# A change to a kernel

A Trainium2 kernel in raw Bass. Each change is traced through the code before it is run; then its result is given, and at the end why.

## The inputs

From the reference program:

~~~python
D_MODEL = 1024
BATCH = 1
SEQ = 256
DEPTH = 1
SSD_EXPAND = 2
D_INNER = SSD_EXPAND * D_MODEL
SSD_HEAD_DIM = 64
SSD_HEADS = D_INNER // SSD_HEAD_DIM
SSD_GROUPS = 8
SSD_STATE = 128
SSD_CONV = 5
SSD_CHUNK = 128
CONV_DIM = D_INNER + 2 * SSD_GROUPS * SSD_STATE
ATTN_HEAD_DIM = 64
ATTN_Q_HEADS = D_MODEL // ATTN_HEAD_DIM
ATTN_KV_HEADS = 4
ATTN_WIDTH = ATTN_Q_HEADS * ATTN_HEAD_DIM
KV_WIDTH = ATTN_KV_HEADS * ATTN_HEAD_DIM
WINDOW = 128
BLOCK = 128
N_BUCKETS = 32
MAX_DISTANCE = 128
D_FF = 4 * D_MODEL
EPS = 1e-6
IN_SPLITS = (D_INNER, CONV_DIM, 2 * SSD_HEADS, ATTN_WIDTH, KV_WIDTH, KV_WIDTH, 2 * D_MODEL)
N_IN = sum(IN_SPLITS)
GRID_W = 64
N_HEADS = 8
HEAD_DIM = 64
ATTN_WIDTH_2 = N_HEADS * HEAD_DIM
CONV_WIDTH = D_MODEL // 2
CONV_K = 3
WIN_ROWS_MAX = 8
WIN_COLS = 16
Q_COL_BLOCK = 16
KEY_COL_SPAN = 32
D_FF_2 = 4 * D_MODEL
NEG_INF = -1e30
PROJ_SPLITS = [ATTN_WIDTH_2, ATTN_WIDTH_2, ATTN_WIDTH_2, CONV_WIDTH, CONV_WIDTH, CONV_WIDTH, D_MODEL]
def setup_inputs(seed=0):
    out = dict(first_inputs(seed))
    for name, value in second_inputs(seed + 1).items():
        if name != "x":
            out[name + "_2"] = value
    return out
def setup_inputs(seed=0):
    import zlib
    import numpy as np
    out = dict(_drawn_inputs(seed))
    spreads = {}
    factors = {'attn_sink': 8.0,
     'norm1_g_2': 4.884,
     'q_norm_g_2': 64.0,
     'k_norm_g_2': 64.0,
     'norm2_g_2': 35.408,
     'rpb_2': 8.0}
    for name, (base, spread) in spreads.items():
        noise = np.random.default_rng([zlib.crc32(name.encode()), seed]).standard_normal(out[name].shape)
        drawn = base * np.exp(spread * noise) if base else spread * noise
        out[name] = __import__('jax').numpy.asarray(drawn.astype(out[name].dtype))
    for name, factor in factors.items():
        out[name] = (out[name] * factor).astype(out[name].dtype)
    return out
~~~

## The kernel

This version passes the check below. Parts that the changes do not touch are left out, as marked.

~~~python
from contextlib import ExitStack
import concourse.bass as bass
from concourse import mybir
F32 = mybir.dt.float32
F32R = mybir.dt.float32r
ALU = mybir.AluOpType
ACT = mybir.ActivationFunctionType
AX_X = mybir.AxisListType.X
P = 128
TOK = 256
RT = TOK // P
D = 1024
EPS = 1e-6
NEG = -1e30
D_INNER = 2048
HEADS = 32
GROUPS = 8
PER_GROUP = HEADS // GROUPS
# ... lines 19 to 25 left out
HD = 64
# ... lines 27 to 63 left out
PARAMS = [
    ("ident", P), ("flip", P), ("tri", 4 * P), ("gain", 32), ("ssd_gain", 16), ("conv_w", 5 * 32), ("conv_b", 32),
# ... lines 66 to 72 left out
STRETCHES = [
    ("q", S_Q, "feat", 4), ("kv", S_KV, "kv", 2), ("dt", S_DT, "dt", 1), ("xbc", S_XBC, "feat", 16),
# ... lines 75 to 94 left out
def build(nc, w_stream, w_dt, x_in, params_in, table_in, onehot_in, gate_bias_in, post_in, rpb_in,
# ... lines 96 to 98 left out
    with ctx:
# ... lines 100 to 109 left out
        ident = param("ident")
# ... lines 111 to 127 left out
        a_pos = scratch("a_pos", [P, 2 * HEADS])
        neg_sink = scratch("neg_sink", [P, Q_HEADS])
        dt = scratch("dt", [P, RT, 2 * HEADS])
        adt = scratch("adt", [P, RT, 2 * HEADS])
        sums = scratch("sums", [P, 4, HEADS])
# ... lines 133 to 143 left out
        ot_hi = at("ot_hi", [P, 8, TOK], 100352, F32R)
# ... lines 145 to 147 left out
        bc = at("bc", [P, 16, TOK], 116736)
        btok = at("btok", [P, RT, 1024], 133120)
        conv_in = [at(f"conv_in{i}", [P, 4, XROW], 141376 + 8256 * i) for i in range(2)]
        conv_acc = [at(f"conv_acc{i}", [P, 4, TOK], 141376 + 8256 * i + 4160) for i in range(2)]
        xtok = at("xtok", [P, RT, D_INNER], 159584)
        dtw = at("dtw", [P, 6, RT, 2 * HEADS], 159584)
# ... lines 154 to 158 left out
        logit1 = [at(f"logit1_{i}", [P, 4, TOK], 116736 + 4096 * i) for i in range(2)]
        prob_t1 = [at(f"prob_t1_{i}", [P, RT, 4, P], 124928 + 4096 * i) for i in range(2)]
# ... lines 161 to 185 left out
        logit2 = [at(f"logit2_{i}", [P, 4, TOK], 161856 + 4096 * i) for i in range(2)]
        prob_t2 = [at(f"prob_t2_{i}", [P, RT, 4, P], 170048 + 4096 * i) for i in range(2)]
# ... lines 188 to 191 left out
        ps = ctx.enter_context(nc.psum_tensor("ps", [P, 8, 512], F32))
# ... lines 193 to 206 left out
        negmax_ready, exp_ready, prob_ready, ot_hi_ready = (
            sem("negmax_ready"), sem("exp_ready"), sem("prob_ready"), sem("ot_hi_ready"))
        conv_tap0, conv_tapped, conv_silu = sem("conv_tap0"), sem("conv_tapped"), sem("conv_silu")
# ... lines 210 to 224 left out
        def ready(eng, key):
            eng.wait_ge(*where[key][2])
        def emptied(eng, key):
            eng.wait_ge(drained[where[key][0]], where[key][1] + 1)
        def drain_of(key):
            return drained[where[key][0]], 1
# ... lines 231 to 234 left out
        def _(pe):
            def claim(key, b):
                if uses[b]:
                    pe.wait_ge(drained[b], uses[b])
                where[key] = [b, uses[b], None]
                uses[b] += 1
# ... lines 241 to 252 left out
            gathered = {"ao": (ot_hi, ot_lo), "so": (yt_hi, yt_lo), "wo": (ht_hi, ht_lo),
# ... lines 254 to 256 left out
            def stream(s):
                name, form, chunk, part, opens, closes = slots[s]
                hi, lo = w_hi[s % SPLIT_RING], w_lo[s % SPLIT_RING]
                pe.wait_ge(lo_ready, s + 1)
                if form == "acc":
                    a_hi, a_lo = gathered[name]
                    for n in range(2):
                        for r in range(RT):
                            b = 2 * n + r
                            if opens:
                                claim((name, n, r), b)
                            for kt in range(2):
                                k = 2 * part + kt
                                cols = slice(kt * 1024 + n * 512, kt * 1024 + n * 512 + 512)
                                ins = three(ps[:, b, :], a_hi[:, k, r * P:r * P + P],
                                            a_lo[:, k, r * P:r * P + P], hi[:, cols], lo[:, cols],
                                            False, opens and kt == 0, closes and kt == 1)
                            if closes and b < 3:
                                ins.then_inc(*fill_of((name, n, r)))
                    ins.then_inc(piece_done, 1)
                    if closes:
                        where[(name, 1, 1)][2] = (piece_done, s + 1)
                    return
                if form == "dt":
                    b = 2 * pair[0]
                    claim("dt", b)
# ... lines 283 to 292 left out
                for half in range(2):
                    b = 2 * pair[0] + half
                    key = (name, chunk, half)
                    if opens:
                        claim(key, b)
# ... lines 298 to 307 left out
                    for i, (o, tokens, cols, still) in enumerate(regions):
                        for kt in range(4):
                            k = 4 * part + kt
                            c = slice(kt * 512 + cols.start, kt * 512 + cols.stop)
                            ins = three(o, ht_hi[:, k, tokens], ht_lo[:, k, tokens], hi[:, c], lo[:, c],
                                        still, opens and i == 0 and kt == 0, closes and kt == 3)
                    if half == 1:
                        ins.then_inc(piece_done, 1)
                        if closes:
                            where[key][2] = (piece_done, s + 1)
                    elif closes:
                        ins.then_inc(*fill_of(key))
                if closes:
                    pair[0] ^= 1
            def turn_pairs(name, source, count, first=0):
                for j in range(first, first + count):
                    key = (name, j)
                    b = 4 + j % 4
                    claim(key, b)
                    for i in range(2):
                        for r in range(RT):
                            f = (2 * j + i) * P
                            ins = pe.transpose(ps[:, b, i * TOK + r * P:i * TOK + r * P + P],
                                               source[:, r, f:f + P], ident)
# ... lines 332 to 335 left out
            def mix_turn(j):
                src = gates if j == 0 else gates2
                for q in range(4):
                    if q % 2 == 0:
                        pe.wait_ge(mixed_ready, 4 * j + 2 * (q // 2 + 1))
                    turn_pairs(f"mix{j}", src, 1, q)
            def scores(name, a, q_tile, k_tile, rows, n=4):
                for h in range(4):
                    if h % 2 == 0:
                        key = (name + "s", a, h // 2)
                        claim(key, 4 + h // 2)
                    qa, ka, rs = q_tile(h), k_tile(h), rows(h)
                    r = a // (4 if name == "a1" else 2)
                    ins = pe.matmul(ps[:, 4 + h // 2, (h % 2) * TOK:(h % 2) * TOK + TOK],
                                    qa[rs, (1 - r) * P:(1 - r) * P + P], ka[rs, :], start=True, stop=True)
                    if h % 2:
                        ins.then_inc(*fill_of(key))
            def prob_turn(name, a, half, logit):
# ... lines 354 to 364 stand in the diff
                g = a % 4
                e = g % 2
                claim(("a1o", a), 7)
                emptied(pe, ("a1p", a, 1))
                for jt in range(RT):
                    ins = pe.matmul(ps[e * HD:e * HD + HD, 7, :], v_tok[:, jt, g * HD:g * HD + HD],
                                    prob_t1[a % 2][:, jt], start=jt == 0, stop=jt == 1)
                ins.then_inc(*fill_of(("a1o", a)))
            def values2(a):
                claim(("a2o", a), 7)
                emptied(pe, ("a2p", a, 1))
                for place, h in enumerate(HEAD_ORDER):
                    head = 4 * (a % 2) + h
                    e = h % 2
                    for jt in range(RT):
                        ins = pe.matmul(ps[e * HD:e * HD + HD, 7, (h // 2) * P:(h // 2) * P + P],
                                        v2[:, jt, head * HD:head * HD + HD],
                                        prob_t2[a % 2][:, jt, place], start=jt == 0, stop=jt == 1)
                ins.then_inc(*fill_of(("a2o", a)))
            def conv_turn(c):
# ... lines 385 to 395 stand in the diff
                pe.wait_ge(adt_ready, 1)
                for i, (m, c, d) in enumerate(((1, 0, 1), (0, 1, 0), (3, 1, 1), (2, 0, 0))):
                    ins = pe.matmul(ps[:, 7, i * HEADS:i * HEADS + HEADS], tri[:, m],
                                    adt[:, c, d * HEADS:d * HEADS + HEADS], start=True, stop=True)
                ins.then_inc(*fill_of("sums"))
            def ssd_diagonal(g):
                claim(("y", g), 4)
                pe.wait_ge(decay_scaled, 4 * (g + 1))
                for c in range(RT):
                    for h in range(PER_GROUP):
                        o = c * GW + h * HD
                        f = g * GW + h * HD
                        for d in range(2):
                            ins = pe.matmul(ps[:, 4, o:o + HD], decay[2 * c + d][:, h, :],
                                            xtok[:, c, f:f + HD], start=d == 0, stop=d == 1)
                ins.then_inc(*fill_of(("y", g)))
                claim(("state", g), 7)
                pe.wait_ge(x_state_ready, 2 * (g + 1))
                for i in range(RT):
                    ins = pe.matmul(ps[:, 7, i * GW:i * GW + GW], btok[:, 1 - i, g * P:g * P + P],
                                    x_state[:, i, :], start=True, stop=True)
                ins.then_inc(*fill_of(("state", g)))
            def ssd_decay(g, u):
                i = 4 * g + u
                claim(("decay", i), 5 + u % 2)
# ... lines 421 to 423 left out
            def ssd_cb(g):
                claim(("cb", g), 7)
                for c in range(RT):
                    ins = pe.matmul(ps[:, 7, c * P:c * P + P], bc[:, g, c * P:c * P + P],
                                    bc[:, 8 + g, c * P:c * P + P], start=True, stop=True)
                ins.then_inc(*fill_of(("cb", g)))
            def ssd_across(g):
                emptied(pe, ("state", g))
                claim(("off", g), 7)
                for i in range(RT):
                    ins = pe.matmul(ps[:, 7, i * GW:i * GW + GW], bc[:, 8 + g, i * P:i * P + P],
# ... lines 435 to 439 left out
            claim("rel", 0)
# ... lines 441 to 443 left out
            for s in range(SLOTS):
                name, form, chunk, part, opens, closes = slots[s]
                if name == "q" and chunk == 0:
                    emptied(pe, ("norm0", 2 * part)), emptied(pe, ("norm0", 2 * part + 1))
                if name == "mi" and chunk == 0:
# ... lines 449 to 451 left out
                if name == "mi2" and chunk == 0:
                    emptied(pe, ("norm3", 2 * part)), emptied(pe, ("norm3", 2 * part + 1))
                if name == "ao" and opens:
                    emptied(pe, ("a1o", 7))
# ... lines 456 to 458 left out
                    emptied(pe, ("mix0", part))
                if name == "wo2":
                    emptied(pe, ("mix1", part))
                if name in ("mo", "mo2"):
                    pe.wait_ge(ff_ready, part + 1 + (16 if name == "mo2" else 0))
                if name == "ab2" and opens:
                    emptied(pe, ("a2o", 3))
# ... lines 466 to 477 stand in the diff
                    if s == 7:
                        for c in range(2):
                            for h in range(2):
                                emptied(pe, ("q", c, h))
# ... lines 482 to 491 stand in the diff
                    if s == 25:
                        pe.wait_ge(conv_silu, 8)
                    ssd_decay(s - 25, 0)
                    ssd_decay(s - 25, 1)
                    ssd_cb(s - 25)
                    ssd_decay(s - 25, 2)
                    ssd_decay(s - 25, 3)
                if 0 <= s - 26 < GROUPS:
                    ssd_across(s - 26)
                if 36 <= s < 40:
                    for j in range(2 * (s - 36), 2 * (s - 36) + 2):
                        pe.wait_ge(y_normed, j + 1)
                        turn_pairs("yt", xtok, 1, j)
                if s == S_WO - 1:
                    mix_turn(0)
                if s == S_MI - 1:
                    norm_turn(1)
                if s == S_Q2 - 1:
                    norm_turn(2)
# ... lines 511 to 522 stand in the diff
                        for j in range(4):
                            emptied(pe, ("qk", j))
                        emptied(pe, ("v2", 0, 0)), emptied(pe, ("v2", 0, 1))
# ... lines 526 to 531 stand in the diff
                    norm_turn(3)
        piece_of = []
        n = 0
        for s in range(SLOTS):
            piece_of.append(None if s == S_DT else n)
            n += s != S_DT
        @block.sync
        def _(sp):
# ... lines 540 to 559 left out
        def _(act):
# ... lines 561 to 565 left out
            def split_hi(s):
# ... lines 567 to 569 left out
                act.activation(w_hi[s % SPLIT_RING][:, 0:width(s)], raw[s % RAW_RING][:, 0:width(s)],
                               ACT.Copy).then_inc(hi_ready, 1)
# ... lines 572 to 588 left out
            def turned_hi_gain(name, j, dest, column):
                ready(act, (name, j))
                for i in range(2):
                    ins = act.activation(dest[:, 2 * j + i, :],
                                         ps[:, bank((name, j)), i * TOK:i * TOK + TOK],
                                         ACT.Copy, scale=column(2 * j + i))
                ins.then_inc(turned_hi, 1)
            def mix_hi(j):
                for q in range(4):
                    ready(act, (f"mix{j}", q))
                    act.activation(ht_hi[:, 2 * q:2 * q + 2, :],
                                   ps[:, bank((f"mix{j}", q)), :].rearrange("p (a b) -> p a b", a=2),
                                   ACT.Copy).then_inc(turned_hi, 1)
            def post_squares(name):
                for n in range(2):
                    for r in range(RT):
                        ready(act, (name, n, r))
                        act.activation(hn[:, r, n * 512:n * 512 + 512], ps[:, 2 * n + r, :], ACT.Square,
                                       accum_out=ssq[:, 2 * n + r:2 * n + r + 1]).then_inc(ssq_ready, 1)
            def exps(a, logit, first, sink):
                act.wait_ge(negmax_ready, first + a + 1)
                k = a % 2
                for h in range(4):
                    ins = act.activation(logit[k][:, h, :], logit[k][:, h, :], ACT.Exp,
                                         bias=soft[:, k, 1, h:h + 1], accum_out=soft[:, k, 3, h:h + 1])
                if sink:
                    ins = act.activation(soft[:, k, 4, :], soft[:, k, 2, :], ACT.Exp)
                ins.then_inc(exp_ready, 1)
            def prob_out(name, a, half, prob_t):
# ... lines 618 to 624 stand in the diff
                for half in range(2):
                    key = (name, c, half)
                    ready(act, key)
                    if c or name == "mi2":
                        act.wait_ge(ff_ready, 2 * first - 1 + half)
                    act.activation(ff_tmp[half][:, :], ps[:, bank(key), :], ACT.Relu).then_inc(*drain_of(key))
                for half in range(2):
                    act.wait_ge(square_ready, 2 * first + half + 1)
                    act.activation(ff_hi[:, 4 * c + 2 * half:4 * c + 2 * half + 2, :],
                                   ff_tmp[half][:, :].rearrange("p (a b) -> p a b", a=2),
                                   ACT.Copy).then_inc(ff_hi_ready, 1)
# ... lines 636 to 638 left out
            act.activation(a_pos[:, :], param("a_log"), ACT.Exp).then_inc(a_ready, 1)
            ready(act, "rel")
            act.activation(rel_row[:, :], ps[0:Q_HEADS, 0, :], ACT.Copy).then_inc(*drain_of("rel"))
# ... lines 642 to 645 left out
            for s in range(SLOTS):
                if s + AHEAD < SLOTS:
                    split_hi(s + AHEAD)
                name, form, chunk, part, opens, closes = slots[s]
                if name == "q" and closes:
                    for half in range(2):
                        ready(act, ("q", chunk, half))
                        f = 4 * chunk + 2 * half
                        act.activation(q_t[:, f:f + 2, ::-1],
                                       ps[:, bank(("q", chunk, half)), :].rearrange("p (a b) -> p a b", a=2),
                                       ACT.Copy).then_inc(*drain_of(("q", chunk, half)))
                if name == "kv" and closes:
                    for half, dest in enumerate((k_t, v_tok)):
                        ready(act, ("kv", 0, half))
                        act.activation(dest[:, :, :],
                                       ps[:, bank(("kv", 0, half)), :].rearrange("p (a b) -> p a b", a=2),
                                       ACT.Copy).then_inc(*drain_of(("kv", 0, half)))
# ... lines 663 to 686 stand in the diff
                    if c == 0:
                        act.wait_ge(pads_zero, 1)
                    if c >= 2:
                        act.wait_ge(conv_tapped, 4 * (c - 1))
                        if c - 2 < 4:
                            ready(act, ("turn", c - 2, 1))
                    for half in range(2):
                        key = ("xbc", c, half)
                        ready(act, key)
                        act.activation(conv_in[k][:, 2 * half:2 * half + 2, PAD:PAD + TOK],
                                       ps[:, bank(key), :].rearrange("p (a b) -> p a b", a=2),
                                       ACT.Copy).then_inc(*drain_of(key))
                    for i in range(4):
                        if i % 2 == 0:
                            emptied(act, ("xbc", c, i // 2))
                        f = 4 * c + i
                        act.activation(conv_acc[k][:, i, :], conv_in[k][:, i, PAD:PAD + TOK], ACT.Identity,
                                       scale=conv_w[:, 2, f:f + 1], bias=conv_b[:, f:f + 1]).then_inc(conv_tap0, 1)
                if s >= 11 and (s - 11) % 2 == 0 and (s - 11) // 2 < 6:
                    c = (s - 11) // 2
                    ready(act, ("turn", c, 0))
                    if c == 0:
# ... lines 709 to 722 stand in the diff
                        ready(act, key)
                        act.activation(zg[:, r, chunk * 512:chunk * 512 + 512], ps[:, bank(key), :],
                                       ACT.Silu).then_inc(*drain_of(key))
                if 0 <= s - 26 < GROUPS:
                    key = ("state", s - 26)
                    ready(act, key)
                    act.activation(state[:, :, :], ps[:, 7, :].rearrange("p (a b) -> p a b", a=2),
                                   ACT.Copy).then_inc(*drain_of(key))
                if 0 <= s - 25 < GROUPS:
                    for u in range(4):
                        key = ("decay", 4 * (s - 25) + u)
                        ready(act, key)
                        act.activation(decay[u][:, :, :],
                                       ps[:, 5 + u % 2, :].rearrange("p (h l) -> p h l", h=4),
                                       ACT.Exp).then_inc(*drain_of(key))
                if 0 <= s - 27 < GROUPS:
                    g = s - 27
                    act.wait_ge(gated, g + 1)
                    for c in range(RT):
                        if g or c:
                            act.wait_ge(gsq_ready, 2 * g + c)
                        act.activation(junk[:, :], xtok[:, c, g * GW:g * GW + GW], ACT.Square,
# ... lines 745 to 765 left out
                if name in ("mi", "mi2") and closes:
                    feed_forward(name, chunk)
# ... lines 768 to 774 left out
                if name in ("q2", "k2") and closes:
                    part_of = 0 if name == "q2" else 1
                    for r in range(RT):
                        key = (name, 0, r)
                        ready(act, key)
                        link(act.activation(qk2[:, r, part_of * 512:part_of * 512 + 512],
                                            ps[:, bank(key), :], ACT.Copy))
                        if part_of or r:
                            act.wait_ge(hsum_ready, 2 * part_of + r)
                        act.activation(ff_tmp[0][:, :], ps[:, bank(key), :],
                                       ACT.Square).then_inc(*drain_of(key))
# ... lines 786 to 788 left out
                if name == "v2" and closes:
                    for r in range(RT):
                        ready(act, ("v2", 0, r))
                        act.activation(v2[:, r, :], ps[:, bank(("v2", 0, r)), :],
                                       ACT.Copy).then_inc(*drain_of(("v2", 0, r)))
                if s == 93:
                    for j in range(4):
                        key = ("qk", j)
                        ready(act, key)
# ... lines 798 to 806 stand in the diff
                    ready(act, ("a2o", a))
# ... lines 808 to 815 stand in the diff
                        key = (name, 0, half)
                        ready(act, key)
                        act.activation(dest[:, 2 * half:2 * half + 2, :],
                                       ps[:, bank(key), :].rearrange("p (a b) -> p a b", a=2),
                                       ACT.Copy).then_inc(*drain_of(key))
                if s == S_CH2 + 2:
                    emptied(act, ("ch2", 0, 0)), emptied(act, ("ch2", 0, 1))
                    for i in range(4):
                        act.activation(acc2[:, i, :], z2[:, i, 1:1 + TOK], ACT.Copy,
                                       scale=conv_w2[:, 1, i:i + 1]).then_inc(tap2_ready, 1)
                if s == S_CH2 + 4:
                    act.wait_ge(conv2_ready, 1)
                    act.activation(co_hi[:, :, :], acc2[:, :, :], ACT.Copy).then_inc(co_hi_ready, 1)
                if name == "g2" and closes:
                    for r in range(RT):
                        key = ("g2", chunk, r)
                        ready(act, key)
                        if chunk == 0 and r == 0:
                            act.wait_ge(prob_ready, 12)
                        act.activation(gates2[:, r, chunk * 512:chunk * 512 + 512], ps[:, bank(key), :],
                                       ACT.Sigmoid).then_inc(*drain_of(key))
# ... lines 837 to 844 left out
        def _(dve):
# ... lines 846 to 867 left out
            def norm(source, dest=hn):
                root_of(2, False)
                for r in range(RT):
                    dve.tensor_scalar(dest[:, r, :], source[:, r, :], rstd[:, r:r + 1], None,
                                      ALU.mult).then_inc(hn_ready, 1)
            def turned_lo_gain(name, j, hi, lo, column):
# ... lines 874 to 880 left out
                ins.then_inc(*drain_of((name, j)))
            def mix_lo(j):
                for q in range(4):
# ... lines 884 to 886 left out
                    dve.tensor_tensor(ht_lo[:, 2 * q:2 * q + 2, :],
                                      ps[:, bank(key), :].rearrange("p (a b) -> p a b", a=2),
                                      ht_hi[:, 2 * q:2 * q + 2, :].bitcast(F32),
                                      ALU.subtract).then_inc(*drain_of(key))
            def post_norm(name, which):
                root_of(4, True)
                for n in range(2):
                    for r in range(RT):
                        cols = slice(n * 512, n * 512 + 512)
                        dve.tensor_tensor(hn[:, r, cols], ps[:, 2 * n + r, :], g_post[:, which, cols],
                                          ALU.mult).then_inc(*drain_of((name, n, r)))
# ... lines 898 to 902 left out
                                                 x[:, r, cols], ALU.mult, ALU.add).then_inc(x_ready, 1)
            def add_residual(name):
                for n in range(2):
                    for r in range(RT):
                        cols = slice(n * 512, n * 512 + 512)
                        ready(dve, (name, n, r))
                        dve.tensor_tensor(x[:, r, cols], ps[:, 2 * n + r, :], x[:, r, cols],
# ... lines 910 to 915 stand in the diff
                    dve.scalar_tensor_tensor(logit[k][:, 2 * half:2 * half + 2, :],
                                             ps[:, 4 + half, :].rearrange("p (h j) -> p h j", h=2),
                                             HD ** -0.5, bias(half), ALU.mult,
                                             ALU.add).then_inc(*drain_of(key))
                emptied(dve, (name + "s", a, 0)), emptied(dve, (name + "s", a, 1))
                link(dve.tensor_reduce(soft[:, k, 0, :], logit[k][:, :, :], AX_X, ALU.max))
                if sink is None:
# ... lines 923 to 929 left out
            def softmax_divide(a, logit, first, sink):
                k = a % 2
                dve.wait_ge(exp_ready, first + a + 1)
                if sink:
                    link(dve.tensor_tensor(soft[:, k, 3, :], soft[:, k, 3, :], soft[:, k, 4, :], ALU.add))
                link(dve.reciprocal(soft[:, k, 5, :], soft[:, k, 3, :]))
                for h in range(4):
                    ins = dve.tensor_scalar(logit[k][:, h, :], logit[k][:, h, :], soft[:, k, 5, h:h + 1],
                                            None, ALU.mult)
                ins.then_inc(prob_ready, 1)
# ... lines 940 to 957 left out
            def conv_taps(c, tiles):
                k = c % 2
                done = {}
                for n, tap in enumerate((0, 1, 3, 4)):
                    for i in tiles:
                        f = 4 * c + i
                        if n == 0:
                            dve.wait_ge(conv_tap0, 4 * c + i + 1)
                        else:
                            dve.wait_ge(dve_chain, done[i])
                        ins = dve.scalar_tensor_tensor(conv_acc[k][:, i, :], conv_in[k][:, i, tap:tap + TOK],
                                                       conv_w[:, tap, f:f + 1], conv_acc[k][:, i, :],
                                                       ALU.mult, ALU.add)
                        if n < 3:
                            chain[0] += 1
                            done[i] = chain[0]
                            ins.then_inc(dve_chain, 1)
                        else:
                            ins.then_inc(conv_tapped, 1)
            def per_head(values, count, first=None):
                return values.unsqueeze(2).to_broadcast([P, count, HD])
            def ssd_skip(g):
                cols = slice(g * GW, g * GW + GW)
                ready(dve, ("y", g))
                dve.wait_ge(x_state_ready, 2 * (g + 1))
                for c in range(RT):
                    v = xtok[:, c, cols].rearrange("p (h d) -> p h d", h=PER_GROUP)
                    link(dve.tensor_tensor(v, v, per_head(param("d_skip")[:, 4 * g:4 * g + 4], 4), ALU.mult))
                dve.tensor_tensor(xtok[:, :, cols], ps[:, 4, :].rearrange("p (c f) -> p c f", c=2),
                                  xtok[:, :, cols], ALU.add).then_inc(*drain_of(("y", g)))
            def ssd_masks(g):
                ready(dve, ("cb", g))
# ... lines 990 to 992 left out
                ins.then_inc(*drain_of(("cb", g)))
                emptied(dve, ("cb", g))
            def ssd_scale(g, u):
                c, d = u // 2, u % 2
                emptied(dve, ("decay", 4 * g + u))
                for h in range(PER_GROUP):
                    col = d * HEADS + 4 * g + h
# ... lines 1000 to 1002 left out
            def ssd_gate(g):
                cols = slice(g * GW, g * GW + GW)
                ready(dve, ("off", g))
                for i in range(RT):
                    ins = dve.tensor_tensor(y_off[:, i].rearrange("p (h d) -> p h d", h=PER_GROUP),
                                            ps[:, 7, i * GW:i * GW + GW].rearrange("p (h d) -> p h d", h=PER_GROUP),
                                            per_head(sums[:, i, 4 * g:4 * g + 4], 4), ALU.mult)
                ins.then_inc(*drain_of(("off", g)))
                emptied(dve, ("off", g))
                emptied(dve, ("y", g))
                link(dve.tensor_tensor(xtok[:, :, cols], xtok[:, :, cols], y_off[:, :, :], ALU.add))
                if g % 2 == 0:
                    emptied(dve, ("z", g // 2, 0)), emptied(dve, ("z", g // 2, 1))
                dve.tensor_tensor(xtok[:, :, cols], xtok[:, :, cols], zg[:, :, cols],
# ... lines 1017 to 1028 left out
            def mix(j, dest, first, second):
                for n in range(2):
                    for r in range(RT):
                        a = dest[:, r, n * 512:n * 512 + 512]
                        b = dest[:, r, D + n * 512:D + n * 512 + 512]
                        key = (second, n, r)
                        ready(dve, key)
                        own, other = (a, b) if j == 0 else (b, a)
                        dve.tensor_tensor(own, ps[:, 2 * n + r, :], own, ALU.mult).then_inc(*drain_of(key))
# ... lines 1038 to 1040 left out
            def gate_first(name, dest, half):
                for n in range(2):
                    for r in range(RT):
                        ready(dve, (name, n, r))
                        v = dest[:, r, half * D + n * 512:half * D + n * 512 + 512]
                        dve.tensor_tensor(v, ps[:, 2 * n + r, :], v, ALU.mult).then_inc(*drain_of((name, n, r)))
# ... lines 1047 to 1053 left out
            for s in range(SLOTS):
                if s + AHEAD < SLOTS:
                    split_lo(s + AHEAD)
                name, form, chunk, part, opens, closes = slots[s]
                if s == S_DT:
                    ready(dve, "dt")
                    for r in range(RT):
                        ins = dve.tensor_tensor(dtw[:, 0, r], ps[:, bank("dt"), r * 64:r * 64 + 64],
                                                param("dt_bias"), ALU.add)
                    ins.then_inc(*drain_of("dt"))
                    emptied(dve, "dt")
                    dve.scalar_tensor_tensor(dtw[:, 1], dtw[:, 0], -1.0, dtw[:, 0], ALU.mult,
# ... lines 1066 to 1073 stand in the diff
                    e = g % 2
                    dve.wait_ge(ot_hi_ready, a + 1)
                    rows, tiles = slice(e * HD, e * HD + HD), slice(4 * (g // 2), 4 * (g // 2) + 4)
                    dve.tensor_tensor(ot_lo[rows, tiles, r * P:r * P + P],
                                      ps[rows, 7, :].rearrange("p (h i) -> p h i", h=4),
                                      ot_hi[rows, tiles, r * P:r * P + P].bitcast(F32),
                                      ALU.subtract).then_inc(*drain_of(("a1o", a)))
                if 0 <= s - 7 < 8:
                    a = s - 7
                    r, g = a // 4, a % 4
                    if a == 0:
                        dve.wait_ge(bias1_landed, 16)
                    at0 = P * (1 - r)
# ... lines 1087 to 1108 stand in the diff
                    ssd_masks(s - 25)
                    for u in range(4):
                        ssd_scale(s - 25, u)
                if 0 <= s - 26 < GROUPS:
                    ssd_gate(s - 26)
                if name == "gate" and closes:
                    if chunk == 0:
                        dve.wait_ge(gate_bias_landed, 32)
                    for r in range(RT):
                        key = ("gate", chunk, r)
                        ready(dve, key)
                        v = gates[:, r, chunk * 512:chunk * 512 + 512]
                        dve.tensor_tensor(v, ps[:, bank(key), :], v, ALU.add).then_inc(*drain_of(key))
# ... lines 1122 to 1124 left out
                if s == 36:
                    dve.wait_ge(groot_ready, 1)
                    link(dve.reciprocal(gstat[:, 1, :], gstat[:, 2, :]))
                    for g in range(GROUPS):
                        for c in range(RT):
                            v = xtok[:, c, g * GW:g * GW + GW]
# ... lines 1131 to 1147 left out
                if name in ("mi", "mi2") and closes:
                    feed_forward(name, chunk)
# ... lines 1150 to 1154 left out
                if name in ("q2", "k2") and closes:
# ... lines 1156 to 1162 left out
                if s == S_K2 + 1:
                    dve.wait_ge(hsum_ready, 4)
                    mean(HD, hstat[:, 1, :], hstat[:, 0, :]).then_inc(hmean_ready, 1)
                    dve.wait_ge(hroot_ready, 1)
                    link(dve.reciprocal(hstat[:, 1, :], hstat[:, 2, :]))
                    for part_of in range(2):
                        for r in range(RT):
                            o = (2 * part_of + r) * HEADS2
# ... lines 1171 to 1178 stand in the diff
                    dve.wait_ge(ot_hi_ready, 8 + a + 1)
                    dve.tensor_tensor(o2_lo[:, 2 * g:2 * g + 2, r * P:r * P + P],
                                      ps[:, 7, 0:2 * P].rearrange("p (h i) -> p h i", h=2),
                                      o2_hi[:, 2 * g:2 * g + 2, r * P:r * P + P].bitcast(F32),
                                      ALU.subtract).then_inc(*drain_of(("a2o", a)))
                if 0 <= s - 94 < 4:
                    a = s - 94
                    r, g = a // 2, a % 2
                    if a == 0:
# ... lines 1188 to 1193 stand in the diff
                    for half in range(2):
                        key = ("ch2", 0, half)
                        ready(dve, key)
                        f = slice(2 * half, 2 * half + 2)
                        dve.tensor_tensor(z2[:, f, 1:1 + TOK],
                                          ps[:, bank(key), :].rearrange("p (a b) -> p a b", a=2),
                                          cc2[:, f, :], ALU.mult).then_inc(*drain_of(key))
# ... lines 1201 to 1229 left out
        def _(pool):
# ... lines 1231 to 1244 left out
            def decay_inputs(g):
                for u in range(4):
                    c, d = u // 2, u % 2
                    i = 4 * g + u
                    if i >= 3:
                        ready(pool, ("decay", i - 3))
                    col = d * HEADS + 4 * g
# ... lines 1252 to 1255 left out
            def state_inputs(g):
                if g:
                    ready(pool, ("state", g - 1))
                for i in range(RT):
                    pool.tensor_tensor(x_state[:, i, :].rearrange("p (h d) -> p h d", h=4),
                                       xtok[:, 1 - i, g * GW:g * GW + GW].rearrange("p (h d) -> p h d", h=4),
                                       sums[:, 2 + i, 4 * g:4 * g + 4].unsqueeze(2).to_broadcast([P, 4, HD]),
                                       ALU.mult).then_inc(x_state_ready, 1)
            pool.wait_ge(conv_silu, 8)
            pool.wait_ge(adt_ready, 1)
            pool.wait_ge(state_scaled, 1)
            for c in range(6):
                emptied(pool, ("turn", c, 0)), emptied(pool, ("turn", c, 1))
# ... lines 1269 to 1298 left out
def packed(inputs):
# ... lines 1300 to 1309 left out
    q = w_in[:, COL_Q:COL_Q + 1024].reshape(D, 2, 2, 4, HD).transpose(0, 1, 3, 2, 4).reshape(D, 1024)
    ao = f["w_attn_out"][0].reshape(2, 2, 4, HD, D).transpose(0, 2, 1, 3, 4).reshape(1024, D)
# ... lines 1312 to 1334 left out
    par = {
        "ident": np.eye(P), "flip": np.eye(P)[::-1], "tri": np.concatenate([k <= l, k >= l, k > l, k < l], 1),
# ... lines 1337 to 1373 left out
~~~

## The check

Each version is built for the chip and then run in the instruction-level simulator with its race detector on. The run must end, and the outputs must be finite and agree with the reference within bounds. A version can fail by a data race, a semaphore race, a deadlock, NaN or inf, wrong values, a read of memory that it has not written, or a refusal by the build. The simulator fills memory that was never written with NaN and refuses most reads of bytes that still belong to an earlier tile.

## Change 1, to the kernel above

~~~diff
--- before.py
+++ after.py
@@ -354,11 +354,11 @@
                 key = (name + "p", a, half)
                 if half == 0:
                     pe.wait_ge(prob_ready, a + 1 + (8 if name == "a2" else 0))
-                claim(key, 6)
+                claim(key, 6 + half)
                 for h in range(2):
                     for jt in range(RT):
                         o = (2 * jt + h) * P
-                        ins = pe.transpose(ps[:, 6, o:o + P],
+                        ins = pe.transpose(ps[:, 6 + half, o:o + P],
                                            logit[a % 2][:, 2 * half + h, jt * P:jt * P + P], flip)
                 ins.then_inc(*fill_of(key))
             def values1(a):
@@ -385,11 +385,11 @@
                 pe.wait_ge(conv_silu, c + 1)
                 for r in range(RT):
                     key = ("turn", c, r)
-                    claim(key, 6 + r)
+                    claim(key, 4 + r)
                     for i in range(4):
                         src = conv_acc[c % 2][:, i, r * P:r * P + P] if c < 4 else \
                             bc[:, 4 * (c - 4) + i, r * P:r * P + P]
-                        ins = pe.transpose(ps[:, 6 + r, i * P:i * P + P], src, ident)
+                        ins = pe.transpose(ps[:, 4 + r, i * P:i * P + P], src, ident)
                     ins.then_inc(*fill_of(key))
             def decay_sums():
                 claim("sums", 7)
@@ -466,12 +466,12 @@
                 if name == "cv2" and opens:
                     pe.wait_ge(co_ready, 1)
                 stream(s)
-                if 0 <= s - 9 < 8:
-                    prob_turn("a1", s - 9, 0, logit1)
+                if s >= 11 and (s - 11) % 2 == 0 and (s - 11) // 2 < 6:
+                    conv_turn((s - 11) // 2)
                 if 0 <= s - 10 < 8:
                     values1(s - 10)
                 if 0 <= s - 9 < 8:
-                    prob_turn("a1", s - 9, 1, logit1)
+                    prob_turn("a1", s - 9, 0, logit1)
                 if 0 <= s - 7 < 8:
                     g = (s - 7) % 4
                     e = g % 2
@@ -482,10 +482,10 @@
                         emptied(pe, ("kv", 0, 0)), emptied(pe, ("kv", 0, 1))
                     scores("a1", s - 7, lambda h: q_t[:, 4 * (g // 2) + h, :],
                            lambda h: k_t[:, g // 2, :], lambda h: slice(e * HD, e * HD + HD))
-                if s == 9:
+                if 0 <= s - 9 < 8:
+                    prob_turn("a1", s - 9, 1, logit1)
+                if s == 8:
                     decay_sums()
-                if s >= 11 and (s - 11) % 2 == 0 and (s - 11) // 2 < 6:
-                    conv_turn((s - 11) // 2)
                 if 0 <= s - 26 < GROUPS:
                     ssd_diagonal(s - 26)
                 if 0 <= s - 25 < GROUPS:
@@ -511,12 +511,10 @@
                 if s == 92:
                     pe.wait_ge(qk_normed, 4)
                     turn_pairs("qk", qk2, 4)
-                if 0 <= s - 96 < 4:
-                    prob_turn("a2", s - 96, 0, logit2)
                 if 0 <= s - 97 < 4:
                     values2(s - 97)
                 if 0 <= s - 96 < 4:
-                    prob_turn("a2", s - 96, 1, logit2)
+                    prob_turn("a2", s - 96, 0, logit2)
                 if 0 <= s - 94 < 4:
                     a = s - 94
                     if a == 0:
@@ -526,6 +524,8 @@
                     scores("a2", a, lambda i: qk2_t[:, 2 * (a % 2) + HEAD_ORDER[i] // 2, :],
                            lambda i: qk2_t[:, 4 + 2 * (a % 2) + HEAD_ORDER[i] // 2, :],
                            lambda i: slice((i // 2) * HD, (i // 2) * HD + HD))
+                if 0 <= s - 96 < 4:
+                    prob_turn("a2", s - 96, 1, logit2)
                 if s == S_WO2 - 1:
                     mix_turn(1)
                 if s == S_MI2 - 1:
@@ -618,7 +618,7 @@
                 key = (name + "p", a, half)
                 ready(act, key)
                 act.activation(prob_t[a % 2][:, :, 2 * half:2 * half + 2, :],
-                               ps[:, 6, :].rearrange("p (j h i) -> p j h i", j=2, h=2),
+                               ps[:, 6 + half, :].rearrange("p (j h i) -> p j h i", j=2, h=2),
                                ACT.Copy).then_inc(*drain_of(key))
             def feed_forward(name, c):
                 first = 8 * (name == "mi2") + c
@@ -663,24 +663,15 @@
                 if s == S_DT:
                     act.wait_ge(dt_neg, 1)
                     act.activation(dtw[:, 2], dtw[:, 1], ACT.Exp).then_inc(dt_exp, 1)
-                if 0 <= s - 9 < 8:
-                    prob_out("a1", s - 9, 0, prob_t1)
-                if 0 <= s - 9 < 8:
-                    prob_out("a1", s - 9, 1, prob_t1)
-                if 0 <= s - 10 < 8:
-                    a = s - 10
-                    r, g = a // 4, a % 4
-                    e = g % 2
-                    ready(act, ("a1o", a))
-                    act.activation(ot_hi[e * HD:e * HD + HD, 4 * (g // 2):4 * (g // 2) + 4, r * P:r * P + P],
-                                   ps[e * HD:e * HD + HD, 7, :].rearrange("p (h i) -> p h i", h=4),
-                                   ACT.Copy).then_inc(ot_hi_ready, 1)
-                if 0 <= s - 7 < 8:
-                    exps(s - 7, logit1, 0, True)
-                if s == 9:
-                    ready(act, "sums")
-                    act.activation(sums[:, :, :], ps[:, 7, 0:4 * HEADS].rearrange("p (a b) -> p a b", a=4),
-                                   ACT.Exp).then_inc(*drain_of("sums"))
+                if s >= 11 and (s - 11) % 2 == 0 and (s - 11) // 2 < 8:
+                    c = (s - 11) // 2
+                    act.wait_ge(conv_tapped, 4 * (c + 1))
+                    if c == 4:
+                        ready(act, ("a1o", 7))
+                    dest = conv_acc[c % 2][:, :, :] if c < 4 else bc[:, 4 * (c - 4):4 * (c - 4) + 4, :]
+                    act.activation(dest, conv_acc[c % 2][:, :, :], ACT.Silu).then_inc(conv_silu, 1)
+                if 0 <= s - 8 < 8:
+                    exps(s - 8, logit1, 0, True)
                 if name == "xbc" and closes:
                     c = chunk
                     k = c % 2
@@ -709,14 +700,22 @@
                         act.wait_ge(adt_ready, 1)
                     dest = xtok[:, 0, c * 512:c * 512 + 512] if c < 4 else \
                         btok[:, 0, (c - 4) * 512:(c - 4) * 512 + 512]
-                    act.activation(dest, ps[:, 6, :], ACT.Copy).then_inc(*drain_of(("turn", c, 0)))
-                if s >= 10 and (s - 10) % 2 == 0 and (s - 10) // 2 < 8:
-                    c = (s - 10) // 2
-                    act.wait_ge(conv_tapped, 4 * (c + 1))
-                    if c == 4:
-                        ready(act, ("a1o", 7))
-                    dest = conv_acc[c % 2][:, :, :] if c < 4 else bc[:, 4 * (c - 4):4 * (c - 4) + 4, :]
-                    act.activation(dest, conv_acc[c % 2][:, :, :], ACT.Silu).then_inc(conv_silu, 1)
+                    act.activation(dest, ps[:, 4, :], ACT.Copy).then_inc(*drain_of(("turn", c, 0)))
+                if 0 <= s - 10 < 8:
+                    a = s - 10
+                    r, g = a // 4, a % 4
+                    e = g % 2
+                    ready(act, ("a1o", a))
+                    act.activation(ot_hi[e * HD:e * HD + HD, 4 * (g // 2):4 * (g // 2) + 4, r * P:r * P + P],
+                                   ps[e * HD:e * HD + HD, 7, :].rearrange("p (h i) -> p h i", h=4),
+                                   ACT.Copy).then_inc(ot_hi_ready, 1)
+                if 0 <= s - 9 < 8:
+                    prob_out("a1", s - 9, 0, prob_t1)
+                    prob_out("a1", s - 9, 1, prob_t1)
+                if s == 8:
+                    ready(act, "sums")
+                    act.activation(sums[:, :, :], ps[:, 7, 0:4 * HEADS].rearrange("p (a b) -> p a b", a=4),
+                                   ACT.Exp).then_inc(*drain_of("sums"))
                 if name == "z" and closes:
                     for r in range(RT):
                         key = ("z", chunk, r)
@@ -798,9 +797,8 @@
                         act.activation(qk2_t[:, 2 * j:2 * j + 2, ::-1 if j < 2 else 1],
                                        ps[:, bank(key), :].rearrange("p (a b) -> p a b", a=2),
                                        ACT.Copy, scale=qk_gain[:, j // 2:j // 2 + 1]).then_inc(*drain_of(key))
-                if 0 <= s - 96 < 4:
-                    prob_out("a2", s - 96, 0, prob_t2)
-                    prob_out("a2", s - 96, 1, prob_t2)
+                if 0 <= s - 95 < 4:
+                    exps(s - 95, logit2, 8, False)
                 if 0 <= s - 97 < 4:
                     a = s - 97
                     r, g = a // 2, a % 2
@@ -808,8 +806,9 @@
                     act.activation(o2_hi[:, 2 * g:2 * g + 2, r * P:r * P + P],
                                    ps[:, 7, 0:2 * P].rearrange("p (h i) -> p h i", h=2),
                                    ACT.Copy).then_inc(ot_hi_ready, 1)
-                if 0 <= s - 94 < 4:
-                    exps(s - 94, logit2, 8, False)
+                if 0 <= s - 96 < 4:
+                    prob_out("a2", s - 96, 0, prob_t2)
+                    prob_out("a2", s - 96, 1, prob_t2)
                 if name in ("cb2", "cc2") and closes:
                     dest = cb2 if name == "cb2" else cc2
                     for half in range(2):
@@ -910,6 +909,8 @@
                                           ALU.add).then_inc(*drain_of((name, n, r)))
             def softmax_max(name, a, logit, bias, sink):
                 k = a % 2
+                if a >= 2:
+                    ready(dve, (name + "p", a - 2, 1))
                 for half in range(2):
                     key = (name + "s", a, half)
                     ready(dve, key)
@@ -1066,8 +1067,16 @@
                                              ALU.min).then_inc(dt_neg, 1)
                 if s == S_DT + 1:
                     softplus()
-                if 0 <= s - 8 < 8:
-                    softmax_divide(s - 8, logit1, 0, True)
+                if s >= 9 and (s - 9) % 2 == 0 and (s - 9) // 2 < 8:
+                    conv_taps((s - 9) // 2, (0, 1))
+                if s >= 10 and (s - 10) % 2 == 0 and (s - 10) // 2 < 8:
+                    conv_taps((s - 10) // 2, (2, 3))
+                if s >= 11 and (s - 11) % 2 == 0 and (s - 11) // 2 < 6:
+                    c = (s - 11) // 2
+                    ready(dve, ("turn", c, 1))
+                    dest = xtok[:, 1, c * 512:c * 512 + 512] if c < 4 else \
+                        btok[:, 1, (c - 4) * 512:(c - 4) * 512 + 512]
+                    dve.tensor_copy(dest, ps[:, 5, :]).then_inc(*drain_of(("turn", c, 1)))
                 if 0 <= s - 10 < 8:
                     a = s - 10
                     r, g = a // 4, a % 4
@@ -1087,22 +1096,14 @@
                     softmax_max("a1", a, logit1,
                                 lambda half: bias1[:, 4 * g + 2 * half:4 * g + 2 * half + 2, at0:at0 + TOK],
                                 neg_sink[:, 4 * g:4 * g + 4])
-                if s == 10:
+                if 0 <= s - 8 < 8:
+                    softmax_divide(s - 8, logit1, 0, True)
+                if s == 9:
                     emptied(dve, "sums")
                     for i in range(2):
                         ins = dve.tensor_tensor(sums[:, 2 + i, :], sums[:, 2 + i, :],
                                                 dt[:, 1 - i, (1 - i) * HEADS:(1 - i) * HEADS + HEADS], ALU.mult)
                     ins.then_inc(state_scaled, 1)
-                if name == "xbc" and closes:
-                    conv_taps(chunk, (0, 1))
-                if s >= 9 and (s - 9) % 2 == 0 and (s - 9) // 2 < 8:
-                    conv_taps((s - 9) // 2, (2, 3))
-                if s >= 11 and (s - 11) % 2 == 0 and (s - 11) // 2 < 6:
-                    c = (s - 11) // 2
-                    ready(dve, ("turn", c, 1))
-                    dest = xtok[:, 1, c * 512:c * 512 + 512] if c < 4 else \
-                        btok[:, 1, (c - 4) * 512:(c - 4) * 512 + 512]
-                    dve.tensor_copy(dest, ps[:, 7, :]).then_inc(*drain_of(("turn", c, 1)))
                 if 0 <= s - 26 < GROUPS:
                     ssd_skip(s - 26)
                 if 0 <= s - 25 < GROUPS:
@@ -1171,8 +1172,6 @@
                             v = qk2[:, r, part_of * 512:part_of * 512 + 512].rearrange("p (h d) -> p h d", h=HEADS2)
                             dve.tensor_tensor(v, v, per_head(hstat[:, 1, o:o + HEADS2], HEADS2),
                                               ALU.mult).then_inc(qk_normed, 1)
-                if 0 <= s - 95 < 4:
-                    softmax_divide(s - 95, logit2, 8, False)
                 if 0 <= s - 97 < 4:
                     a = s - 97
                     r, g = a // 2, a % 2
@@ -1188,6 +1187,8 @@
                         dve.wait_ge(bias2_masked, 2)
                     softmax_max("a2", a, logit2,
                                 lambda half: bias2[:, r, 4 * g + half:4 * g + half + 3:2, :], None)
+                if 0 <= s - 95 < 4:
+                    softmax_divide(s - 95, logit2, 8, False)
                 if name == "ch2" and closes:
                     emptied(dve, ("cc2", 0, 0)), emptied(dve, ("cc2", 0, 1))
                     dve.wait_ge(pads_zero, 2)
~~~

### Trace

1. The diff in order.
- PE `prob_turn`: half 1 moves from bank 6 to bank 7.
- PE `conv_turn`: banks 6, 7 become 4, 5.
- PE slot order becomes `conv_turn`, `values1`, prob half 0, `scores`, prob half 1. `decay_sums` moves from slot 9 to 8. The a2 part gets the same prob split.
- ACT `prob_out` reads bank `6 + half`. Silu of chunk c moves from slot 10+2c to 11+2c and to the front; `exps(a)` moves one slot later in both attentions; turn copy reads bank 4; `ot_hi` copy, `prob_out` and `sums` (slot 8) follow.
- DVE `softmax_max` gains `ready(dve, (name + "p", a - 2, 1))`. Taps (0,1) move to slot 9+2c and (2,3) to 10+2c; turn copy reads bank 5; divide follows `softmax_max`; the `sums` scaling moves to slot 9.

2. Slot numbers. q takes 4 slots, kv 2, dt 1, xbc 16, so `S_DT` is 6 and xbc runs 7 to 22; chunk c closes at 8+2c. This agrees with the old taps at closure and 9+2c.

3. Bank renaming. Writer and reader agree: `ps[:, 6 + half, o:o + P]` with `ps[:, 6 + half, :]`; `ps[:, 4 + r, ...]` with ACT `ps[:, 4, :]` and DVE `ps[:, 5, :]`. Each operand is a PE write or an ACT/DVE read of PSUM, which is legal. Every fill goes through `claim`, which waits for `drained[b]`.

4. Bank 7. Slot 8: `sums` filled, drained by ACT at the end of slot 8. Slot 9: prob(0,1) claims it, ACT drains in slot 9. Slot 10: `values1(0)` claims it; ACT copies `ot_hi`, DVE subtracts and drains; then prob(1,1). Slot 17: `values1(7)` follows prob(7,1) of slot 16. Both ACT and DVE increment `drained[7]`, but each fill waits for the prior drain, so the increments are chained.

5. Does `values1` see half 0 of `prob_t1`? It waits `emptied(pe, ("a1p", a, 1))`, now on `drained[7]`, while half 0 increments `drained[6]`. Both writers are ACT, half 0 first; the Trainium skill gives ScalarE a strict FIFO queue, and `exps` already signals several activations through its last. Half 1's completion therefore covers half 0.

6. Banks 4 and 5, slot 11. `conv_turn(0)` claims them after scores(3) of slot 10, drained by DVE in `softmax_max(3)`. ACT drains 4 and DVE drains 5, DVE before `softmax_max(4)`. Scores(4) then claims both. DVE's wait on scores(4) comes after its own drain, so no circle arises there.

7. Full cycle test for slot 11.
- PE `conv_turn(0)` needs `conv_silu` 1: ACT slot 11 first, needing `conv_tapped` 4: DVE slot 10.
- `values1(1)` needs prob(1,1) drained: ACT slot 10.
- prob(2,0) needs `prob_ready` 3: divide(2), DVE slot 10.
- scores(4) needs the two turn drains.
- prob(2,1) needs a1o(1) drained: ACT copy, then DVE subtract, both before DVE `softmax_max(4)`.
- `softmax_max(4)` waits for prob(2,1); divide(3) waits for `exps(3)`, at ACT slot 11, which needs negmax 4 from DVE slot 10.
Every edge goes to an earlier slot or earlier item.

8. First trip and sums. Slot 8: `exps(0)` needs negmax from DVE slot 7; divide(0) follows in DVE slot 8. `decay_sums` waits `adt_ready`; `softplus()` sits at DVE slot 7, though the line that increments `adt_ready` is left out. DVE scaling at slot 9 waits `emptied(dve, "sums")`, served by ACT slot 8; prob(0,1), awaited by `softmax_max(2)`, also needs only that.

9. Logit overwrite. With scores(a) issued before prob(a-2,1), the scores fill no longer proves that the old logits were read. The new `ready(..., a - 2, 1)` supplies that proof; half 0 was issued earlier on PE, and matmuls complete in program order. For a of 0 and 1 no a1 predecessor exists. `soft[k]` for a+2 is rewritten after divide(a), which waited for `exps(a)`.

10. `prob_t1` reuse. `prob_out(a)` overwrites what `values1(a-2)` read. It waits for the fill of prob(a), issued after `values1(a-1)` in the same slot. That orders it.

11. Conv pipeline. Taps (0,1) of chunk 0 at DVE slot 9 need `conv_tap0` from ACT slot 8. Chunk 2 at ACT slot 12 waits `conv_tapped` 4 (DVE slot 10) and `ready(act, ("turn", 0, 1))` (PE slot 11). Chunk 6 at slot 20 reuses `conv_acc[0]` after silu(4) on ACT slot 19. Chunk 7 at slot 22 follows silu(5) at slot 21. Per-chunk increments of `conv_tapped` stay 4, in chunk order.

12. `bc` over `logit1` and `prob_t1` (both 116736 to 133120). Silu(4), at slot 19, keeps `ready(act, ("a1o", 7))`; `values1(7)` is slot 17. The last silu is slot 25, ahead of ACT's decay copies; PE waits `conv_silu` 8 after streaming slot 25, so it is reachable.

13. Does the delayed last chunk collide with `zg`? z chunk 0 closes at slot 24, when ACT writes `zg`, while chunk 7's taps (2,3) run at DVE slot 24 and silu(7) at ACT slot 25. If `zg` lay over 141376 to 157888, this would break. Its address is in a left-out line. The pool's decay work does wait `conv_silu` 8, as a tenant of that region would; z carries no such wait. No printed line shows an overlap.

14. Second attention, slot 98. PE: `values2(1)`, prob(2,0), prob(2,1); DVE's a2o subtract precedes. Divide(3) at DVE slot 98 needs `exps(3)`, now ACT slot 98. The g2 block waits `prob_ready` 12 on ACT, so g2 chunk 0 must close no earlier than 98. q2, k2 and v2 end about slot 93, and with the three conv projections following, g2 would close near 101; the slot table is left out. Slot 96: `softmax_max(2)` waits for prob(0,1), which needs divide(0) of slot 95.

15. Weighing. The riskiest new access is scores written ahead of prob half 1, closed by the added `ready` in `softmax_max`. Bank 7 sharing is closed by `claim`. What remains is the unseen address of `zg` against the later silu(7), and the unseen g2 slot; neither is shown to fail. The forecast is a pass.

Verdict before the run: it passes the check (chance of passing: 73 in 100).

### Result

The version passed the check.

## Why change 1 passed

A near version failed with a data race:

~~~text
RaceCondition: Single-core race (core 0)
WRITE(logit1_0_91) without proper synchronization with prior op READ(logit1_0_91) which is PE instruction #518, but this WRITE is only synchronized with PE instructions through #517.
Prior Instruction I-697 :  PE Matmult wait:S[bank_drained7]>=2 out=[dt.float32@ps_set+3584:[[4096, 128], [1, 128]]] in=[dt.float32@params_58_set+128:[[1262, 128], [1, 128]], dt.float32@logit1_0_91_set+512:[[1024, 128], [1, 128]]] start_tensor_calc=True stop_tensor_calc=True is_transpose=True tile_size=(128, 128) tile_position=(0, 0) 
[cut]
~~~

From that version to this one:

~~~diff
--- before.py
+++ after.py
@@ -910,4 +910,6 @@
             def softmax_max(name, a, logit, bias, sink):
                 k = a % 2
+                if a >= 2:
+                    ready(dve, (name + "p", a - 2, 1))
                 for half in range(2):
                     key = (name + "s", a, half)
~~~

The easiest place to break was the reuse of `logit1`. In the new PE order `scores(a)` is issued before `prob_turn(..., a - 2, 1, ...)`, so the scores fill that `softmax_max` awaits no longer shows that half 1's transposes have read the old tile. The added `ready(dve, (name + "p", a - 2, 1))` restores that order before DVE writes the tile again.

The near version lacks only those two lines. Its message shows a transpose reading `logit1_0_91_set+512`, which is the third block of 256 columns, the first of half 1. It writes `ps_set+3584`, and 3584 = 7 × 512, the start of bank 7. The writer is ordered only through PE #517, while the read is #518. The message does not name the writer; likely it is half 1 of `softmax_max` for a = 2, whose last wait was the final matmul of `scores` and #518 the next PE instruction.

In the earlier passing kernel both prob halves preceded `scores` on PE. The Trainium skill states that matmuls complete in program order, so the scores fill covered them. The deciding rule comes from code and message: a wait covers PE work only up to the instruction carrying its increment.

On a chip. No chip run of this version is shown, and a pass in the simulator leaves that open.

The trace in hindsight. The forecast was right. Step 9 decided it: it found the early scores and the added `ready`, which the near run confirms. Step 8 is false where it says prob(0,1) "also needs only that" (the `sums` drain). `prob_turn` also has `pe.wait_ge(prob_ready, a + 1 ...)` on half 0, issued earlier on PE, so divide(0) of slot 8 is needed as well; the order still closes. Step 5 rests on FIFO issue for ACT completion; the pass shows only that the checker accepts it. Steps 13 and 14 rested on left-out lines: the address of `zg`, the z and g2 slots; "near 101" was a guess. The pass settles both doubts for the simulator.

To carry over. When a reorder on PE puts a producer's next fill ahead of a read of the old tile, check that the overwriting engine's waits also cover that read, by its own fill or a later PE instruction's or through another engine that waited for one, since the fill's semaphore covers PE only up to its own instruction.
